# A change to a kernel

A Trainium2 kernel in raw Bass for eight cores. Each change is traced through the code before it is run; then its result is given, and at the end why.

## The reference

~~~python
import math
import jax, jax.numpy as jnp
from jax import lax
import numpy as np
D_MODEL = 2048
BATCH = 4
SEQ = 4096
DEPTH = 1
CHUNK = 64
Q_BLOCK = 128
EPS = 1e-6
NEG_INF = -1e30
ROPE_THETA = 10000.0
MLA_HEADS = 8
Q_LORA = 512
KV_LORA = 256
QK_NOPE = 128
QK_ROPE = 64
V_HEAD = 128
MLA_WIDTH = MLA_HEADS * V_HEAD
FOX_HEADS = 8
FOX_HEAD_DIM = 128
FOX_WIDTH = FOX_HEADS * FOX_HEAD_DIM
MIX_WIDTH = MLA_WIDTH + FOX_WIDTH
IN_SPLITS = (Q_LORA, KV_LORA, QK_ROPE, FOX_WIDTH, FOX_WIDTH, FOX_WIDTH, FOX_HEADS)
IN_DIM = sum(IN_SPLITS)
FFN_HIDDEN = ((8 * D_MODEL // 3 + 255) // 256) * 256
kernel_name = "hybrid_mla_fox_parallel_heads"
def rms_norm(x, g):
    xf = x.astype(jnp.float32)
    y = xf * lax.rsqrt(jnp.mean(xf * xf, axis=-1, keepdims=True) + EPS)
    return y.astype(x.dtype) * g
def apply_rope(x, cos, sin):
    half = x.shape[-1] // 2
    x1, x2 = x[..., :half], x[..., half:]
    return jnp.concatenate([x1 * cos - x2 * sin, x2 * cos + x1 * sin], axis=-1)
def block_attention(q, k, v, scale, causal_unit, log_decay=None):
    B, H, S, _ = q.shape
    dv = v.shape[-1]
    n_blocks = S // Q_BLOCK
    key_unit = jnp.arange(S) // causal_unit
    def one_block(i):
        start = i * Q_BLOCK
        q_i = lax.dynamic_slice_in_dim(q, start, Q_BLOCK, axis=2)
        t = start + jnp.arange(Q_BLOCK)
        s = jnp.einsum('bhqd,bhkd->bhqk', q_i, k).astype(jnp.float32) * scale
        if log_decay is not None:
            c_i = lax.dynamic_slice_in_dim(log_decay, start, Q_BLOCK, axis=2)
            s = s + c_i[..., :, None] - log_decay[..., None, :]
        allowed = key_unit[None, :] <= (t // causal_unit)[:, None]
        s = jnp.where(allowed, s, NEG_INF)
        p = jax.nn.softmax(s, axis=-1).astype(v.dtype)
        return jnp.einsum('bhqk,bhkd->bhqd', p, v)
    out = lax.map(one_block, jnp.arange(n_blocks))
    return out.transpose(1, 2, 0, 3, 4).reshape(B, H, S, dv)
def setup_inputs(seed: int = 0) -> dict:
    key = jax.random.key(seed)
    ks = jax.random.split(key, 20)
    def nrm(k, shape, fan_in):
        return jax.random.normal(k, shape, jnp.float32) * fan_in ** -0.5
    def gain(k, shape):
        return 1.0 + 0.02 * jax.random.normal(k, shape, jnp.float32)
    x = jax.random.normal(ks[0], (BATCH, SEQ, D_MODEL), jnp.float32)
    offset = jax.random.randint(ks[1], (BATCH,), 0, 4096, dtype=jnp.int32)
    positions = (jnp.arange(SEQ, dtype=jnp.int32)[None, :] + offset[:, None]).astype(jnp.int32)
    return {
        "x": x,
        "positions": positions,
        "g_attn_norm": gain(ks[2], (DEPTH, D_MODEL)),
        "w_in": nrm(ks[3], (DEPTH, D_MODEL, IN_DIM), D_MODEL),
        "b_forget": jax.random.uniform(ks[4], (DEPTH, FOX_HEADS), jnp.float32, 1.0, 4.0),
        "g_q_lat": gain(ks[5], (DEPTH, Q_LORA)),
        "w_uq": nrm(ks[6], (DEPTH, Q_LORA, MLA_HEADS * (QK_NOPE + QK_ROPE)), Q_LORA),
        "g_kv_lat": gain(ks[7], (DEPTH, KV_LORA)),
        "w_ukv": nrm(ks[8], (DEPTH, KV_LORA, MLA_HEADS * (QK_NOPE + V_HEAD)), KV_LORA),
        "g_out_mla": gain(ks[9], (DEPTH, MLA_WIDTH)),
        "g_out_fox": gain(ks[10], (DEPTH, FOX_WIDTH)),
        "w_out": nrm(ks[11], (DEPTH, MIX_WIDTH, D_MODEL), MIX_WIDTH),
        "g_ffn_norm": gain(ks[12], (DEPTH, D_MODEL)),
        "w_gate": nrm(ks[13], (DEPTH, D_MODEL, FFN_HIDDEN), D_MODEL),
        "w_up": nrm(ks[14], (DEPTH, D_MODEL, FFN_HIDDEN), D_MODEL),
        "w_down": nrm(ks[15], (DEPTH, FFN_HIDDEN, D_MODEL), FFN_HIDDEN),
        "g_final_norm": gain(ks[16], (D_MODEL,)),
    }
def reference(x, positions, g_attn_norm, w_in, b_forget, g_q_lat, w_uq, g_kv_lat,
              w_ukv, g_out_mla, g_out_fox, w_out, g_ffn_norm, w_gate, w_up, w_down,
              g_final_norm):
    B, S, _ = x.shape
    inv_freq = ROPE_THETA ** (-jnp.arange(0, QK_ROPE, 2, dtype=jnp.float32) / QK_ROPE)
    ang = positions.astype(jnp.float32)[..., None] * inv_freq
    cos = jnp.cos(ang)[:, :, None, :].astype(x.dtype)
    sin = jnp.sin(ang)[:, :, None, :].astype(x.dtype)
    split_idx = list(np.cumsum(IN_SPLITS)[:-1])
    for l in range(DEPTH):
        h = rms_norm(x, g_attn_norm[l])
        proj = h @ w_in[l]
        q_lat, kv_lat, k_rope, fq, fk, fv, f_logit = jnp.split(proj, split_idx, axis=-1)
        q = (rms_norm(q_lat, g_q_lat[l]) @ w_uq[l]).reshape(B, S, MLA_HEADS, QK_NOPE + QK_ROPE)
        q_nope, q_pe = q[..., :QK_NOPE], q[..., QK_NOPE:]
        q_pe = apply_rope(q_pe, cos, sin)
        kv = (rms_norm(kv_lat, g_kv_lat[l]) @ w_ukv[l]).reshape(B, S, MLA_HEADS, QK_NOPE + V_HEAD)
        k_nope, v_mla = kv[..., :QK_NOPE], kv[..., QK_NOPE:]
        k_pe = apply_rope(k_rope[:, :, None, :], cos, sin)
        k_pe = jnp.broadcast_to(k_pe, (B, S, MLA_HEADS, QK_ROPE))
        q_mla = jnp.concatenate([q_nope, q_pe], axis=-1).transpose(0, 2, 1, 3)
        k_mla = jnp.concatenate([k_nope, k_pe], axis=-1).transpose(0, 2, 1, 3)
        v_mla = v_mla.transpose(0, 2, 1, 3)
        o_mla = block_attention(q_mla, k_mla, v_mla, 1.0 / math.sqrt(QK_NOPE + QK_ROPE), CHUNK)
        o_mla = o_mla.transpose(0, 2, 1, 3).reshape(B, S, MLA_WIDTH)
        q_fox = fq.reshape(B, S, FOX_HEADS, FOX_HEAD_DIM).transpose(0, 2, 1, 3)
        k_fox = fk.reshape(B, S, FOX_HEADS, FOX_HEAD_DIM).transpose(0, 2, 1, 3)
        v_fox = fv.reshape(B, S, FOX_HEADS, FOX_HEAD_DIM).transpose(0, 2, 1, 3)
        log_f = jax.nn.log_sigmoid(f_logit.astype(jnp.float32) + b_forget[l].astype(jnp.float32))
        c = jnp.cumsum(log_f.transpose(0, 2, 1), axis=-1)
        o_fox = block_attention(q_fox, k_fox, v_fox, 1.0 / math.sqrt(FOX_HEAD_DIM), 1, c)
        o_fox = o_fox.transpose(0, 2, 1, 3).reshape(B, S, FOX_WIDTH)
        mixed = jnp.concatenate([rms_norm(o_mla, g_out_mla[l]), rms_norm(o_fox, g_out_fox[l])], axis=-1)
        x = x + mixed @ w_out[l]
        h2 = rms_norm(x, g_ffn_norm[l])
        x = x + (jax.nn.silu(h2 @ w_gate[l]) * (h2 @ w_up[l])) @ w_down[l]
    return rms_norm(x, g_final_norm)
~~~

## The kernel

This version passes the check below. Parts that the changes do not touch are left out, as marked.

~~~python
import contextlib
import math
import numpy as np
import concourse.bass as bass
import concourse.mybir as mybir
from concourse.bass_utils import run_bass_kernel_spmd
F32 = mybir.dt.float32
BF16 = mybir.dt.bfloat16
I32 = mybir.dt.int32
U8 = mybir.dt.uint8
AF = mybir.ActivationFunctionType
ALU = mybir.AluOpType
AX = mybir.AxisListType
D = 2048
S = 4096
NB = 32
NO = 16
FF = 5632
NCH = FF // 128
EPS = 1e-6
QSCALE = 1.0 / math.sqrt(192.0)
FSCALE = 1.0 / math.sqrt(128.0)
PI = float(np.pi)
NEG = -1.0e30
ARENA_BYTES = 211968
GROUPED = ("c", "ca", "c2", "c3", "cs", "cq0", "cq1", "pos", "rope", "cb", "cl0", "cl1", "cr0", "cr1", "x0a")
ENGS = ("pe", "act", "dve", "pool", "sp")
class Op:
    __slots__ = ("eng", "fn", "deps", "needed", "count", "dma_sem")
    def __init__(self, eng, fn, dma_sem):
        self.eng = eng
        self.fn = fn
        self.deps = []
        self.needed = False
        self.count = None
        self.dma_sem = dma_sem
def _base(k):
    return k[0] if isinstance(k, tuple) else k
class Prog:
    def __init__(self, nc):
        self.nc = nc
        self.ops = {e: [] for e in ENGS}
        self.state = {}
        self.inherit = {}
        self.touch = {}
        self.last_dma = {}
    def op(self, eng, fn, reads=(), writes=(), dma_sem=None):
        o = Op(eng, fn, dma_sem)
        deps = []
# ... lines 50 to 88 left out
    def emit(self):
# ... lines 90 to 97 left out
        with contextlib.ExitStack() as st:
            sems = {n: st.enter_context(nc.semaphore(n)) for n in all_names}
# ... lines 100 to 138 left out
_DTSZ = {F32: 4, BF16: 2, I32: 4, U8: 1}
class Arena:
    def __init__(self, P, arena_ap):
        self.P = P
        self.a = arena_ap
        self.top = 0
        self.live = []
        self.dead = []
        self.uid = 0
        self.peak = 0
        self.cap = ARENA_BYTES
    def alloc(self, name, shape, dt, parts=128):
        self.uid += 1
        name = "%s#%d" % (name, self.uid)
        n = 1
        for s in shape:
            n *= s
        size = (n * _DTSZ[dt] + 63) // 64 * 64
        off = self.top
        self.top += size
        self.peak = max(self.peak, self.top)
        assert self.top <= self.cap, ("SBUF arena overflow", name, self.top)
        inh = []
        for (nm, o, s) in self.dead:
            if o < off + size and off < o + s:
                inh.extend(self.P.touch.get(nm, {}).values())
        self.P.inherit[name] = inh
        self.live.append((name, off, size))
        v = self.a[0:parts, off:off + n * _DTSZ[dt]].bitcast(dt)
        if len(shape) == 2:
            v = v.rearrange("p (a b) -> p a b", a=shape[0])
        elif len(shape) == 3:
            v = v.rearrange("p (a b c) -> p a b c", a=shape[0], b=shape[1])
        return name, v
    def at(self, name, shape, dt, off):
        self.uid += 1
        name = "%s#%d" % (name, self.uid)
        n = 1
        for s in shape:
            n *= s
        size = n * _DTSZ[dt]
        assert off % 64 == 0 and off + size <= ARENA_BYTES, (name, off, size)
        inh = []
        for (nm, o, s) in self.dead + self.live:
            if o < off + size and off < o + s:
                inh.extend(self.P.touch.get(nm, {}).values())
        self.P.inherit[name] = inh
        self.dead.append((name, off, size))
        v = self.a[:, off:off + size].bitcast(dt)
        if len(shape) == 2:
            v = v.rearrange("p (a b) -> p a b", a=shape[0])
        elif len(shape) == 3:
            v = v.rearrange("p (a b c) -> p a b c", a=shape[0], b=shape[1])
        return name, v
    def mark(self):
        return (self.top, len(self.live))
    def release(self, mark):
        top, nl = mark
        self.dead.extend(self.live[nl:])
        del self.live[nl:]
        self.top = top
def build_program():
    nc = bass.Bass("TRN2", target_bir_lowering=False)
    def din(name, shape, dt=F32):
        return nc.dram_tensor(name, list(shape), dt, kind="ExternalInput").ap()
    xT = din("xT", [8, 128, 16, 512])
    x_own = din("x_own", [S // 2, D])
    pos_d = din("pos", [S], I32)
    w_vf = din("w_vf", [3, 128, 16, 344])
    w_kl = din("w_kl", [128, 16, 384])
    w_ql = din("w_ql", [128, 16, 512])
# ... lines 210 to 233 left out
    out_d = nc.dram_tensor("out", [S // 2, D], F32, kind="ExternalOutput").ap()
    def scratch(name, shape, dt=BF16):
        return nc.dram_tensor(name, list(shape), dt, kind="Internal").ap()
    KTM = scratch("s_ktm", [8, 128, S])
    KTF = scratch("s_ktf", [8, 128, S])
    VM = scratch("s_vm", [S, 1024])
    VF = scratch("s_vf", [S, 1024])
    QTN = scratch("s_qtn", [8, 128, S // 2])
    QTP = scratch("s_qtp", [8, 64, S // 2])
    QTF = scratch("s_qtf", [8, 128, S // 2])
    OTS = scratch("s_ots", [16, 128, S // 2])
    KPE = scratch("s_kpe", [64, S])
    ROPE = scratch("s_rope", [3, 32, S], F32)
    CB = scratch("s_cb", [3, 8, NB, 128])
    KVN = scratch("s_kvn", [8, 128, 2, 512])
    QNT = scratch("s_qnt", [4, 128, 4, 512])
    X1S = scratch("s_x1", [NO, 128, D], F32)
    H2S = scratch("s_h2", [8, 128, 16, 128])
    with contextlib.ExitStack() as es:
        arena_t = es.enter_context(nc.sbuf_tensor("arena", [128, ARENA_BYTES], U8))
        ps_all = es.enter_context(nc.psum_tensor("bank", [128, 4096], F32))[:]
        banks = [ps_all[:, i * 512:(i + 1) * 512] for i in range(8)]
        P = Prog(nc)
        A = Arena(P, arena_t[:])
        BK = [("ps", i) for i in range(8)]
        def bf_bank(i):
            return banks[i][:].bitcast(BF16).rearrange("p (a b) -> p a b", a=8)
        def dma(q, out, in_, reads, writes, sem):
            return P.op(q, lambda e: e.dma_start(out=out, in_=in_), reads=reads, writes=writes, dma_sem=sem)
        def mm(out, lhsT, rhs, start, stop, reads, writes):
            return P.op("pe", lambda e: e.matmul(out, lhsT=lhsT, rhs=rhs, start=start, stop=stop), reads=reads, writes=writes)
        def tr(out, in_, reads, writes):
            return P.op("pe", lambda e: e.transpose(out=out, in_=in_, identity=identb), reads=list(reads) + [k_identb], writes=writes)
        def act(out, in_, func, reads, writes, bias=None, scale=None, accum=None):
            kw = {}
            if bias is not None:
                kw["bias"] = bias
            if scale is not None:
                kw["scale"] = scale
            if accum is not None:
                kw["accum_out"] = accum
            return P.op("act", lambda e: e.activation(out=out, in_=in_, func=func, **kw), reads=reads, writes=writes)
        def amul(out, in_, c, reads, writes):
            return P.op("act", lambda e: e.mul(out=out, in_=in_, mul=c), reads=reads, writes=writes)
        def tcopy(eng, out, in_, reads, writes):
            if eng == "act":
                return P.op("act", lambda e: e.copy(out=out, in_=in_), reads=reads, writes=writes)
            return P.op(eng, lambda e: e.tensor_copy(out=out, in_=in_), reads=reads, writes=writes)
        def tt(eng, out, in0, in1, op, reads, writes):
            return P.op(eng, lambda e: e.tensor_tensor(out=out, in0=in0, in1=in1, op=op), reads=reads, writes=writes)
        def ts(eng, out, in0, s1, s2, op0, op1, reads, writes):
            if s2 is None:
                return P.op(eng, lambda e: e.tensor_scalar(out=out, in0=in0, scalar1=s1, scalar2=None, op0=op0), reads=reads, writes=writes)
            return P.op(eng, lambda e: e.tensor_scalar(out=out, in0=in0, scalar1=s1, scalar2=s2, op0=op0, op1=op1), reads=reads, writes=writes)
        def stt(eng, out, in0, scalar, in1, op0, op1, reads, writes):
            return P.op(eng, lambda e: e.scalar_tensor_tensor(out=out, in0=in0, scalar=scalar, in1=in1, op0=op0, op1=op1), reads=reads, writes=writes)
        def memset(eng, ap, val, writes):
            return P.op(eng, lambda e: e.memset(ap, val), writes=writes)
        def finish():
            P.emit()
            build_program.peak = A.peak
            return nc
# ... lines 296 to 299 left out
        k_hpib, hpib = A.alloc("hpib", [1], F32)
# ... lines 301 to 308 left out
        def rsqrt_mean(ssq_ap, k_ssq, n_feat, out_ap, k_out, width):
            o = cnt_sm[0] % 2
            cnt_sm[0] += 1
            lnv = lnv_all[:, o * 32:o * 32 + width]
            act(lnv, ssq_ap, AF.Ln, [k_ssq, k_epsb], [(k_lnv, o)], bias=epsb, scale=1.0 / n_feat)
            act(out_ap, lnv, AF.Exp, [(k_lnv, o)], [k_out], scale=-0.5)
# ... lines 315 to 318 left out
        k_if, invf = A.alloc("invf", [1], F32)
        k_dlt, dlt = A.alloc("dlt", [2, NO], F32)
        k_gat, gat = A.alloc("gat", [16], F32)
        k_gq, gq = A.alloc("gq", [4], F32)
        k_gkv, gkv = A.alloc("gkv", [2], F32)
# ... lines 324 to 326 left out
        dma("act", dlt, dlt_d.rearrange("p (a n) -> p a n", a=2), [], [k_dlt], "ca")
        dma("act", gq, g_q, [], [k_gq], "ca")
        dma("act", gkv, g_kv, [], [k_gkv], "ca")
        memset("dve", onesb, 1.0, [k_onesb])
        NT = 8
# ... lines 332 to 335 left out
        wvf = wvf.rearrange("p a (k c) -> p a k c", k=16)
        k_wql, wql = A.alloc("wql", [16, 512], BF16)
        off_ql = A.live[-1][1]
        k_wfq, wfq = A.alloc("wfq", [8, 16, 128], BF16)
# ... lines 340 to 351 left out
        k_kst, kst = A.alloc("kst", [4, 512], BF16)
        k_lst, lst = A.alloc("lst", [4, 512], BF16)
        k_fac, fac = A.alloc("fac", [512], F32)
        k_pst, pst = A.alloc("pst", [512], F32)
        k_cs, cs = A.alloc("cs", [512], F32)
        off_fac = A.live[-3][1]
        def rope_tables():
            tb0 = off_fq
            k_pi, pos_i = A.at("pos_i", [1024], I32, tb0)
            k_pf, pos_f = A.at("pos_f", [1024], F32, tb0 + 4096)
            k_t1, t1 = A.at("t1", [1024], F32, tb0 + 8192)
            k_kk, kk_ = A.at("kk", [1024], F32, tb0 + 12288)
            k_cos, cosT = A.at("cosT", [1024], F32, tb0 + 16384)
            k_sin, sinT = A.at("sinT", [1024], F32, tb0 + 20480)
            for q in range(4):
                dma("act", pos_i[q * 32:(q + 1) * 32, :], pos_d[q * 1024:(q + 1) * 1024].partition_broadcast(32), [], [(k_pi, q)], "pos")
            MAGIC = 12582912.0
            C1 = 6.28125
            C2 = 2 * PI - 6.28125
            tcopy("dve", pos_f, pos_i, [(k_pi, q) for q in range(4)], [k_pf])
            ts("dve", pos_f, pos_f, invf, None, ALU.mult, None, [k_pf, k_if], [k_pf])
            ts("dve", t1, pos_f, 1.0 / (2 * PI), MAGIC, ALU.mult, ALU.add, [k_pf], [k_t1])
            ts("dve", kk_, t1, -MAGIC, None, ALU.add, None, [k_t1], [k_kk])
            stt("dve", t1, kk_, -C1, pos_f, ALU.mult, ALU.add, [k_kk, k_pf], [k_t1])
            stt("dve", pos_f, kk_, -C2, t1, ALU.mult, ALU.add, [k_kk, k_t1], [k_pf])
            ts("dve", pos_f, pos_f, -3.1415925, 3.1415925, ALU.max, ALU.min, [k_pf], [k_pf])
            stt("dve", t1, pos_f, -1.0, pos_f, ALU.mult, ALU.max, [k_pf], [k_t1])
            act(cosT, t1, AF.Sin, [k_t1, k_hpib], [k_cos], bias=hpib, scale=-1.0)
            ts("dve", kk_, t1, -PI / 2, None, ALU.add, None, [k_t1], [k_kk])
            stt("dve", t1, kk_, -1.0, kk_, ALU.mult, ALU.max, [k_kk], [k_t1])
            act(sinT, t1, AF.Sin, [k_t1, k_hpib], [k_sin], bias=hpib, scale=-1.0)
            act(kk_, pos_f, AF.Sign, [k_pf], [k_kk])
            tt("dve", sinT, sinT, kk_, ALU.mult, [k_sin, k_kk], [k_sin])
            ts("dve", t1, sinT, -1.0, None, ALU.mult, None, [k_sin], [k_t1])
            for ri, (tl, kt) in enumerate(((cosT, k_cos), (sinT, k_sin), (t1, k_t1))):
                for q in range(4):
                    dma("act", ROPE[ri][:, q * 1024:(q + 1) * 1024], tl[q * 32:(q + 1) * 32, :], [kt], [("ROPE", ri, q)], "rope")
        rope_keys = [("ROPE", ri, q) for ri in range(3) for q in range(4)]
        xst = []
        for c in range(4):
            xst.append(A.at("xst%d" % c, [4, 512], F32, off_fq + 8192 * c))
        for c in range(2):
            xst.append((("xs", c), xs[:, c]))
# ... lines 395 to 398 left out
        def x0_load(t):
            for c in range(4):
                k_, t_ = xst[4 * t + c]
                dma("pool", t_, xT[t][:, c * 4:(c + 1) * 4], [], [k_], "xst%d" % (4 * t + c))
# ... lines 403 to 411 left out
        bkc_ = [0]
        held = set()
        def nbank():
            while bkc_[0] % 7 in held:
                bkc_[0] += 1
            b = bkc_[0] % 7
            bkc_[0] += 1
            return b
        def slot_of(t):
            return t if t < 2 else (t - 1) % 2
        def xbuf(t, c):
            if t < 2:
                return xst[4 * t + c]
            r = c % 2
            return (k_xs, r), xs[:, r]
        def prep_load(t, c):
            k_, t_ = xbuf(t, c)
            dma("sp", t_, xT[t][:, c * 4:(c + 1) * 4], [], [k_], "xs%d" % (c % 2))
        def prep_vec(t, c):
            r = c % 2
            s = slot_of(t)
            kx, xv = xbuf(t, c)
            for kk in range(4):
                k = c * 4 + kk
                ts("dve", hT[:, s, k], xv[:, kk], gat[:, k:k + 1], None, ALU.mult, None, [kx, k_gat], [(k_hT, s, k)])
            xf = xv.rearrange("p a b -> p (a b)")
            act(xf, xf, AF.Square, [kx], [kx])
            x2 = xv.rearrange("p (a b) c -> p a b c", a=2)
            tt("dve", x2[:, 0], x2[:, 0], x2[:, 1], ALU.add, [kx], [kx])
            tt("dve", sq[:, r, 0], xv[:, 0], xv[:, 1], ALU.add, [kx], [(k_sq, r)])
        def prep_pe(t, c):
            r = c % 2
            s = slot_of(t)
            mm(banks[7], onesb, sq[:, r, 0], c == 0, c == 3, [k_onesb, (k_sq, r)], [BK[7]])
            if c == 3:
                act(rbc[:, s], banks[7], AF.Ln, [BK[7], k_epsb], [(k_rbc, s)], bias=epsb, scale=1.0 / D)
                act(rbc[:, s], rbc[:, s], AF.Exp, [(k_rbc, s)], [(k_rbc, s)], scale=-0.5)
        def prep_nat(t):
            s = slot_of(t)
            b = nbank()
            for blk in range(4):
                mm(banks[b][:, blk:blk + 1], rbc[:, s, blk * 128:(blk + 1) * 128], identf[:, 0:1], True, True, [(k_rbc, s), k_identf], [BK[b]])
            tcopy("dve", rnat[:, s], banks[b][:, 0:4], [BK[b]], [(k_rnat, s)])
        def hk(s):
            return [(k_hT, s, k) for k in range(16)]
        sqc = [0]
        def lat_mm(t, w, kws, nch):
            s = slot_of(t)
            bs = []
            for ch in range(nch):
                b = nbank()
                bs.append(b)
                if ch < nch - (nch % 2):
                    held.add(b)
                for k in range(16):
                    mm(banks[b][:, 0:512], w[:, k, ch * 128:(ch + 1) * 128], hT[:, s, k], k == 0, k == 15, [(k_hT, s, k), kws(k)], [BK[b]])
            return bs
        k_zq, zq = k_lst, lst
        def lat_sq(bs):
            for i, b in enumerate(bs):
                act(zq[:, i], banks[b][:, 0:512], AF.Square, [BK[b]], [(k_zq, i)])
        def lat_norm(t, bs, g, k_g, feats, dst, dtag):
            s = slot_of(t)
            nb = len(bs)
            b = nbank()
            for i in range(nb):
                mm(banks[b][:, 0:512], onesb, zq[:, i], i == 0, i == nb - 1, [k_onesb, (k_zq, i)], [BK[b]])
            tt("dve", fac, banks[b][:, 0:512], rbc[:, s], ALU.mult, [BK[b], (k_rbc, s)], [k_fac])
            tt("dve", fac, fac, rbc[:, s], ALU.mult, [k_fac, (k_rbc, s)], [k_fac])
            act(fac, fac, AF.Ln, [k_fac, k_epsb], [k_fac], bias=epsb, scale=1.0 / feats)
            act(fac, fac, AF.Exp, [k_fac], [k_fac], scale=-0.5)
            tt("dve", fac, fac, rbc[:, s], ALU.mult, [k_fac, (k_rbc, s)], [k_fac])
            for i in range(nb):
                stt("dve", lst[:, i], banks[bs[i]][:, 0:512], g[:, i:i + 1], fac, ALU.mult, ALU.mult, [BK[bs[i]], k_g, k_fac], [(k_lst, i)])
            dma("sp", dst, lst[:, 0:nb], [(k_lst, i) for i in range(nb)], [dtag], "lst")
        kc_ = [0]
        def kslot():
            r = kc_[0] % 4
            kc_[0] += 1
            return r
        def u_kl(t):
            cs_load(t)
            bs = lat_mm(t, wkl, lambda k: (k_wkl, k // 4), 3)
            return u_kl2(t, bs)
        def cs_load(t):
            for i, ri in enumerate((0, 0, 2, 1)):
                dma("sp", cs[i * 32:(i + 1) * 32, :], ROPE[ri][:, t * 512:(t + 1) * 512], rope_keys, [(k_cs, i)], "cs")
        def u_kl2(t, bs):
            s = slot_of(t)
            lat_sq(bs[0:2])
            b = bs[2]
            tt("dve", pst[0:64], banks[b][0:64, 0:512], cs[0:64], ALU.mult, [BK[b], (k_cs, 0), (k_cs, 1)], [k_pst])
            tt("dve", fac[0:64], banks[b][64:128, 0:512], cs[64:128], ALU.mult, [BK[b], (k_cs, 2), (k_cs, 3)], [k_fac])
            tt("dve", pst[0:64], pst[0:64], fac[0:64], ALU.add, [k_pst, k_fac], [k_pst])
            r = kslot()
            tt("dve", kst[0:64, r], pst[0:64], rbc[0:64, s], ALU.mult, [k_pst, (k_rbc, s)], [(k_kst, r)])
            dma("sp", KPE[:, t * 512:(t + 1) * 512], kst[0:64, r], [(k_kst, r)], [("KPE", t)], "kst%d" % r)
            return bs
        def u_kln(t, bs):
            lat_norm(t, bs[0:2], gkv, k_gkv, 256, KVN[t], ("KVN", t))
        def u_ql(t):
            bs = lat_mm(t, wql, lambda k: k_wql, 4)
            lat_sq(bs)
            return bs
        def u_qln(t, bs):
            lat_norm(t, bs, gq, k_gq, 512, QNT[t // 2], ("QNT", t // 2))
        vc_ = [0]
        def u_V(t, blk, j):
            s = slot_of(t)
            n = t * 4 + blk
            b = nbank()
            for k in range(16):
                mm(banks[b][:, 0:344], hT[:, s, k, blk * 128:(blk + 1) * 128], wvf[:, j, k], k == 0, k == 15, [(k_hT, s, k), (k_wvf, j)], [BK[b]])
            v = vc_[0] % 4
            vc_[0] += 1
            rs = rnat[:, s, blk:blk + 1]
            w = 344 if j < 2 else 336
            if j == 1:
                ts("dve", vst[:, v, 0:w], banks[b][:, 0:w], rs, None, ALU.mult, None, [BK[b], (k_rnat, s)], [(k_vst, v)])
            else:
                act(vst[:, v, 0:w], banks[b][:, 0:w], AF.Identity, [BK[b], (k_rnat, s)], [(k_vst, v)], scale=rs)
            if j == 2:
                ts("dve", flog[:, n, :], banks[b][:, 336:344], rs, None, ALU.mult, None, [BK[b], (k_rnat, s)], [(k_flog, n)])
            dma("sp", VF[n * 128:(n + 1) * 128, j * 344:j * 344 + w], vst[:, v, 0:w], [(k_vst, v)], [("VF", n, j)], "vst%d" % v)
        def u_K(t, h):
            s = slot_of(t)
            b = nbank()
            for k in range(16):
                mm(banks[b][:, 0:512], wfk[:, h, k], hT[:, s, k], k == 0, k == 15, [(k_hT, s, k), (k_wfk, h)], [BK[b]])
            r = kslot()
            tt("dve", kst[:, r], banks[b][:, 0:512], rbc[:, s], ALU.mult, [BK[b], (k_rbc, s)], [(k_kst, r)])
            dma("sp", KTF[h][:, t * 512:(t + 1) * 512], kst[:, r], [(k_kst, r)], [("KTF", h, t)], "kst%d" % r)
        def u_Q(t, h):
            s = slot_of(t)
            g = t // 2
            b = nbank()
            for k in range(16):
                mm(banks[b][:, 0:512], wfq[:, h, k], hT[:, s, k], k == 0, k == 15, [(k_hT, s, k), (k_wfq, h)], [BK[b]])
            r = kslot()
            stt("dve", kst[:, r], banks[b][:, 0:512], FSCALE, rbc[:, s], ALU.mult, ALU.mult, [BK[b], (k_rbc, s)], [(k_kst, r)])
            dma("sp", QTF[h][:, g * 512:(g + 1) * 512], kst[:, r], [(k_kst, r)], [("QTF", h, g)], "kst%d" % r)
        def kq_units(t):
            st = {}
            u = [lambda: st.__setitem__("kl", u_kl(t)), lambda: u_K(t, 0), lambda: u_kln(t, st["kl"])]
            u += [lambda: u_K(t, 1), lambda: (u_K(t, 2), held.clear())]
            u += [lambda h=h: u_K(t, h) for h in range(3, 8)]
            return u
        def own_units(t):
            st = {}
            u = [lambda: st.__setitem__("ql", u_ql(t)), lambda: u_Q(t, 0), lambda: u_qln(t, st["ql"])]
            u += [lambda: u_Q(t, 1), lambda: (u_Q(t, 2), held.clear())]
            u += [lambda h=h: u_Q(t, h) for h in range(3, 8)]
            return u
        def tile_units(t):
            u = [lambda b=b, j=j: u_V(t, b, j) for b in range(4) for j in range(3)]
            return u + kq_units(t) + (own_units(t) if t % 2 == 0 else [])
        def prep_units(t):
            def both(*fs):
                return lambda: [f(*a) for f, a in fs]
            return [both((prep_load, (t, 0)), (prep_load, (t, 1))),
                    both((prep_vec, (t, 0)), (prep_load, (t, 2))),
                    both((prep_vec, (t, 1)), (prep_load, (t, 3)), (prep_pe, (t, 0))),
                    both((prep_vec, (t, 2)), (prep_pe, (t, 1))),
                    both((prep_vec, (t, 3)), (prep_pe, (t, 2))),
                    both((prep_pe, (t, 3)),),
                    both((prep_nat, (t,)),)]
        def weave(main, side):
            n, m = len(main), len(side)
            j = 0
            for i, f in enumerate(main):
                while j < m and j * n <= i * m:
                    side[j]()
                    j += 1
                f()
            while j < m:
                side[j]()
                j += 1
        def prep_first(t):
            for c in range(4):
                prep_vec(t, c)
                prep_pe(t, c)
            prep_nat(t)
        prep_first(0)
        for b in range(4):
            u_V(0, b, 0)
        prep_first(1)
        rope_tables()
        k_wql, wql = A.at("wql2", [16, 512], BF16, off_ql)
        k_wfq, wfq = A.at("wfq2", [8, 16, 128], BF16, off_fq)
        dma("pool", wql, w_ql, [], [k_wql], "wql")
        for h in range(8):
            dma("pool", wfq[:, h], w_fq[h], [], [(k_wfq, h)], "wfq%d" % h)
        for b in range(4):
            u_V(1, b, 0)
        for j in range(1, 3):
            for t in range(2):
                for b in range(4):
                    u_V(t, b, j)
        for f in kq_units(0):
            f()
        for f in kq_units(1):
            f()
        weave(own_units(0), prep_units(2))
        for t in range(2, NT - 1):
            weave(tile_units(t), prep_units(t + 1))
        lu = tile_units(NT - 1)
        for f in lu[:16]:
            f()
        o_ = off_xs
        k_trif, trif = A.at("trif", [128], F32, o_)
        k_onesf, onesf = A.at("onesf", [128], F32, o_ + 512)
        dma("pool", trif, tri_d, [], [k_trif], "c2")
        dma("pool", onesf, ones_d, [], [k_onesf], "c2")
# ... lines 625 to 644 left out
        for t in range(NT):
            dma("pool", kvn[:, t], KVN[t], [("KVN", t)], [(k_kvn, t)], "wfq%d" % t)
        for g in range(4):
            dma("pool", qnt[:, g], QNT[g], [("QNT", g)], [(k_qnt, g)], "qnt%d" % g)
        for sl in range(2):
            memset("dve", Vb[sl][:, :, 128:130], 1.0, [(kV[sl], "ones")])
# ... lines 651 to 677 left out
        def own_v(ap):
            return ap.rearrange("p (g o i) h -> p g o i h", g=4, o=2)[:, :, 0]
        def oth_v(ap):
            return ap.rearrange("p (g o i) h -> p g o i h", g=4, o=2)[:, :, 1]
        def g4(ap):
            return ap.rearrange("p (g i) h -> p g i h", g=4)
        def c_chain1():
            lflat = lpos.rearrange("p n h -> p (n h)")
            bt, bo = nbank(), nbank()
            mm(banks[bt][:, 0:256], trif, lflat, True, True, [k_trif, k_l], [BK[bt]])
            mm(banks[bo][:, 0:256], onesf, lflat, True, True, [k_onesf, k_l], [BK[bo]])
            tcopy("dve", tbc.rearrange("p n h -> p (n h)"), banks[bo][:, 0:256], [BK[bo]], [k_tb])
            tcopy("dve", negc.rearrange("p n h -> p (n h)"), banks[bt][:, 0:256], [BK[bt]], [k_negc])
            tt("dve", g4(psum_), own_v(tbc), oth_v(tbc), ALU.add, [k_tb], [k_ps])
            memset("dve", Sx[:, 0, :], 0.0, [(k_Sx, 0)])
            for a in range(1, NO):
                tt("dve", Sx[:, a, :], Sx[:, a - 1, :], psum_[:, a - 1, :], ALU.add, [(k_Sx, a - 1), k_ps], [(k_Sx, a)])
            sxk = [(k_Sx, a) for a in range(NO)]
            for o, view, oview in ((0, own_v, oth_v), (1, oth_v, own_v)):
                dv = g4(dlt[:, o, :].unsqueeze(2).broadcast_to([128, NO, 8]))
                tt("dve", view(pre), oview(tbc), dv, ALU.mult, [k_tb, k_dlt], [(k_pre, o)])
                tt("dve", view(pre), view(pre), g4(Sx), ALU.add, [(k_pre, o)] + sxk, [(k_pre, o)])
            tt("dve", negc, negc, pre, ALU.add, [k_negc, (k_pre, 0), (k_pre, 1)], [k_negc])
            for g in range(4):
                tt("dve", biasg[:, g], negc, Sx[:, 4 * g:4 * g + 1, :].broadcast_to([128, NB, 8]), ALU.subtract, [k_negc] + sxk, [(k_bg, g)])
                tt("dve", dg[:, :, 8 * g:8 * g + 8], negc[:, 8 * g:8 * g + 8, :].rearrange("p i h -> p h i"),
                   Sx[:, 4 * g:4 * g + 1, :].broadcast_to([128, 8, 8]).rearrange("p i h -> p h i"), ALU.subtract, [k_negc] + sxk, [(k_dg, g)])
            act(wrel.rearrange("p (g i) h -> p g h i", g=4), dg.rearrange("p h (g o i) -> p g h o i", g=4, o=2)[:, :, :, 0], AF.Exp, [(k_dg, g) for g in range(4)], [k_wr], scale=-1.0)
        def c_chain2():
            for j in range(2):
                b = nbank()
                P.op("pe", lambda e, b=b, j=j: e.transpose(out=banks[b][:, 0:128], in_=dg[:, 4 * j:4 * j + 4].rearrange("p h n -> p (h n)"), identity=identf),
                     reads=[(k_dg, g) for g in range(4)] + [k_identf], writes=[BK[b]])
                tcopy("dve", dgT[:, j], banks[b][:, 0:128], [BK[b]], [(k_dgT, j)])
            dk = [(k_dgT, 0), (k_dgT, 1)]
            tcopy("dve", dp[:, 0], dgT, dk, [(k_dp, 0)])
            tt("dve", dr, dgT, dp[:, 0], ALU.subtract, dk + [(k_dp, 0)], [k_dr])
            tcopy("dve", dp[:, 1], dr, [k_dr], [(k_dp, 1)])
            tt("dve", dr, dr, dp[:, 1], ALU.subtract, [k_dr, (k_dp, 1)], [k_dr])
            tcopy("dve", dp[:, 2], dr, [k_dr], [(k_dp, 2)])
            for part in range(3):
                for j in range(2):
                    dma("sp", CB[part][4 * j:4 * j + 4].rearrange("h n t -> (h n) t"), dp[:, part, j], [(k_dp, part)], [("CB", part, j)], "cb")
        c_chain1()
        for f in lu[16:]:
            f()
        c_chain2()
        o_ = off_fk
        k_cl, cl = A.at("cl", [2, S], BF16, o_)
        k_Q1, QT1 = A.at("QT1", [S // 2], BF16, o_ + 16384)
        k_QP, QP = A.at("QP", [2, S // 2], BF16, o_ + 20480)
# ... lines 729 to 745 left out
        QTs = ((k_Q0, QT0), (k_Q1, QT1))
        dma("sp", gout, g_out.partition_broadcast(128), [], [k_gout], "c12")
        memset("dve", kpeT[64:128, :], 0.0, [(k_kpeT, "z")])
        VM_v = VM.rearrange("(n p) c -> p n c", p=128)
        VF_v = VF.rearrange("(n p) c -> p n c", p=128)
        HORD = list(range(8, 16)) + list(range(8))
# ... lines 752 to 793 left out
        def fbank():
            return 3
        QTP_f = QTP.rearrange("h d t -> (h d) t")
        s2c = [0]
        def sslot():
            r = s2c[0] % 4
            s2c[0] += 1
            return r
        def m_qtab(g):
            t = 2 * g
            k_cq, cq = kcq[g % 2], cqb[g % 2]
            for j, rows in enumerate(((0, 0, 0, 0), (2, 1, 2, 1))):
                for i, ri in enumerate(rows):
                    dma("sp", cq[i * 32:(i + 1) * 32, j], ROPE[ri][:, t * 512:(t + 1) * 512], rope_keys, [(k_cq, j, i)], "cq%d" % (g % 2))
# ... lines 808 to 819 left out
        def m_qn(g, h):
            b = fbank()
            for k in range(4):
                mm(banks[b][:, 0:512], wuqn[:, k, h * 128:(h + 1) * 128], qnt[:, g, k], k == 0, k == 3, [k_wuqn, (k_qnt, g)], [BK[b]])
            r = sslot()
            ts("dve", stg[:, r], banks[b][:, 0:512], QSCALE, None, ALU.mult, None, [BK[b]], [(k_stg, r)])
            dma("sp", QTN[h][:, g * 512:(g + 1) * 512], stg[:, r], [(k_stg, r)], [("QTN", h, g)], "stg%d" % r)
        def m_kn(t, h):
            b = fbank()
            for k in range(2):
                mm(banks[b][:, 0:512], wkn[:, k, h * 128:(h + 1) * 128], kvn[:, t, k], k == 0, k == 1, [k_wkn, (k_kvn, t)], [BK[b]])
            r = sslot()
            tcopy("dve", stg[:, r], banks[b][:, 0:512], [BK[b]], [(k_stg, r)])
            dma("sp", KTM[h][:, t * 512:(t + 1) * 512], stg[:, r], [(k_stg, r)], [("KTM", h, t)], "stg%d" % r)
        def m_v(t, blk, hf):
            n = t * 4 + blk
            v = vs2c[0] % 4
            vs2c[0] += 1
            b = fbank()
            for k in range(2):
                mm(banks[b][:, 0:512], kvn[:, t, k, blk * 128:(blk + 1) * 128], wkv[:, k, hf * 512:(hf + 1) * 512], k == 0, k == 1, [k_wkv, (k_kvn, t)], [BK[b]])
            tcopy("dve", vs2[:, v], banks[b][:, 0:512], [BK[b]], [(k_vs2, v)])
            dma("sp", VM[n * 128:(n + 1) * 128, hf * 512:(hf + 1) * 512], vs2[:, v], [(k_vs2, v)], [("VM", n, hf)], "vs2%d" % v)
# ... lines 843 to 859 left out
        def blk_n(m, ty):
            return (m // 4) * 8 + ty * 4 + m % 4
# ... lines 862 to 929 left out
        def bks(u):
            return [BK[u["slot"] + j] for j in range(len(u["tys"]))]
        def pks(u):
            return [(k_PT, u["pslot"] + j) for j in range(len(u["tys"]))]
        def t_qk(u):
# ... lines 935 to 937 left out
            W = 512 - 128 * u["i"]
# ... lines 939 to 949 left out
        def t_sm(u):
            fox = u["hh"] >= 8
            h = u["hh"] % 8
            W = 512 - 128 * u["i"]
# ... lines 954 to 966 left out
        def nop():
            pass
# ... lines 969 to 1000 left out
            def f1():
                P.op("dve", lambda e, o=rcb[:, gs].unsqueeze(2), i_=osb[:, gs, :, 128:129]: e.reciprocal(out=o, in_=i_), reads=ok, writes=[(k_rcb, gs)])
                tt("dve", of3, osb[:, gs, :, 0:128], rcb[:, gs].unsqueeze(2).broadcast_to([128, 4, 128]), ALU.mult, ok + [(k_rcb, gs)], [k_of])
            def f2():
                tt("dve", obf[:, gs], of3, gout[:, hh * 128:(hh + 1) * 128].unsqueeze(1).broadcast_to([128, 4, 128]), ALU.mult, [k_of, k_gout], [(k_obf, gs)])
            def f3():
                tt("dve", osq, of32, of32, ALU.mult, [k_of], [k_sq2])
            def f4():
                P.op("dve", lambda e, o=ssq_att[:, 4 * g:4 * g + 4, hh]: e.tensor_reduce(out=o, in_=os3, axis=AX.X, op=ALU.add),
                     reads=[k_sq2], writes=[(k_ssa, g, hh)])
            def do_tr():
                for j in range(2):
                    b = ob + j
                    tv = banks[b][:, 320:448].bitcast(BF16).rearrange("p (a d) -> p a d", a=2)
                    for q in range(2):
                        tr(tv[:, q, :], obf[:, gs, 2 * j + q], [(k_obf, gs)], [BK[b]])
                    tcopy("dve", OTh[:, sl, g * 512 + j * 256:g * 512 + (j + 1) * 256], tv.rearrange("p a d -> p (a d)"), [BK[b]], [(k_OTh, sl, g, j)])
                dma("sp", OTS[hh][:, g * 512:(g + 1) * 512], OTh[:, sl, g * 512:(g + 1) * 512], [(k_OTh, sl, g, 0), (k_OTh, sl, g, 1)], [("OTS", hh, g)], "OTh%d_%d" % (sl, g))
# ... lines 1019 to 1024 left out
        def pe_cost(u):
            W = 512 - 128 * u["i"]
            c = 0
            for ty in u["tys"]:
                c += (W / 2.4 + 3) * (1 if u["hh"] >= 8 and not u["dia"] else 2) + (W // 128) * 57
            return c
        def act_cost(u):
            W = 512 - 128 * u["i"]
            return (260 if u["hh"] >= 8 and not u["dia"] else 170) + 0.85 * W * len(u["tys"])
# ... lines 1034 to 1036 left out
        GORD = (3, 0, 2, 1)
# ... lines 1038 to 1052 left out
        def x_load(bi):
            a = GORD[bi // 4] * 4 + bi % 4
            r = bi % 3
            dma("sp", xr[r], x_own[a * 128:(a + 1) * 128, :], [], [(k_xr[r], ct) for ct in range(4)], "xr%d" % r)
        def ot_load(gi):
            g = GORD[gi]
            sl = gi % 2
            if gi < 2:
                k_, t_ = A.at("OTg%d" % sl, [16, 512], BF16, off_kl + 57344 + sl * 20608)
                k_OTg.append(k_)
                OTg.append(t_)
            for i in range(2):
                dma("pool", OTg[sl][:, i * 8:(i + 1) * 8, :], OTS_v[:, i * 8:(i + 1) * 8, g * 512:(g + 1) * 512],
                    [("OTS", c, g) for c in range(i * 8, (i + 1) * 8)], [(k_OTg[sl], i)], "OTg%d_%d" % (sl, i))
        gcount = [0]
        fi, credit, flast = 0, 0.0, -2
        U = len(units)
# ... lines 1070 to 1120 left out
        NG = NCH // 4
        def gu_load(c):
            for j, wv in enumerate((w_gate, w_up)):
                sl = 2 * (c % 3) + j
                cc = c % NCH
                dma("pool", wgu[sl], wv[cc], [], [k_w[sl]], "wgu%d" % sl)
# ... lines 1127 to 1142 left out
        def norm2(bi):
            r, s_ = bi % 3, bi % 2
            xk = [(k_xr[r], ct) for ct in range(4)]
            dma("sp", X1S[bi], xr[r], xk, [("X1S", bi)], "x1s%d" % r)
            act(hn2[:, s_], xr[r], AF.Square, xk, [(k_hn2, s_), (k_ss2, bi)], accum=ss2[:, bi:bi + 1])
            rsqrt_mean(ss2[:, bi:bi + 1], (k_ss2, bi), D, rs2[:, bi:bi + 1], (k_rs2, bi), 1)
            stt("dve", hn2[:, s_], xr[r], rs2[:, bi:bi + 1], gffn, ALU.mult, ALU.mult, xk + [(k_rs2, bi), k_gffn, (k_hn2, s_)], [(k_hn2, s_)])
            if bi + 3 < NO:
                x_load(bi + 3)
# ... lines 1152 to 1190 left out
        def wd_load(c):
            cc = c % NCH
            dma("pool", wd[:, c % 8, :], w_down[cc * 128:(cc + 1) * 128, :], [], [(k_wd, c % 8)], "wd%d" % (c % 8))
# ... lines 1194 to 1205 left out
        def down(cs_, i):
            for ct in range(4):
                bk = ((6, 7) + ((0, 1), (2, 3), (4, 5))[ucnt[0] % 3])[dcnt[0] % 4]
                dcnt[0] += 1
                for ci, c in enumerate(cs_):
                    ga = (c // 4) % 2
                    mm(banks[bk], aT[:, ga, c % 4, i * 128:(i + 1) * 128], wd[:, c % 8, ct * 512:(ct + 1) * 512], ci == 0, ci == len(cs_) - 1,
                       [(k_aT, ga, c % 4, i // 4), (k_wd, c % 8)], [BK[bk]])
                xs_ = x1[:, i, ct * 512:(ct + 1) * 512]
                tt("dve", xs_, banks[bk], xs_, ALU.add, [BK[bk], (k_x1, i, ct)], [(k_x1, i, ct)])
        def final(tg, i):
            bi = tg * 8 + i
            xk = [(k_x1, i, ct) for ct in range(4)]
            act(sq5, x1[:, i, :], AF.Square, xk, [k_sq5, (k_ss3, bi)], accum=ss3[:, bi:bi + 1])
            rsqrt_mean(ss3[:, bi:bi + 1], (k_ss3, bi), D, rs3[:, bi:bi + 1], (k_rs3, bi), 1)
        def final2(tg, i):
            bi = tg * 8 + i
            a = GORD[bi // 4] * 4 + bi % 4
            xk = [(k_x1, i, ct) for ct in range(4)]
            stt("dve", x1[:, i, :], x1[:, i, :], rs3[:, bi:bi + 1], gfin, ALU.mult, ALU.mult, xk + [(k_rs3, bi), k_gfin], xk)
            dma("sp", out_d[a * 128:(a + 1) * 128, :], x1[:, i, :], xk, [("out", a)], "xo%d" % i)
        def x1_load(tg, after=()):
            for i in range(8):
                dma("sp", x1[:, i, :], X1S[tg * 8 + i], [("X1S", tg * 8 + i)] + list(after), [(k_x1, i, ct) for ct in range(4)], "xo%d" % i)
# ... lines 1230 to 1259 left out
def own_blocks(par):
    r = []
    for j in range(8):
        r += [4 * j, 4 * j + 3] if par == 0 else [4 * j + 1, 4 * j + 2]
    return r
def key_order(par):
    ow, ot = own_blocks(par), own_blocks(1 - par)
    r = []
    for g in range(4):
        r += ow[4 * g:4 * g + 4] + ot[4 * g:4 * g + 4]
    return r
# ... lines 1271 to 1285 left out
    invf = (10000.0 ** (-np.arange(0, 64, 2, dtype=np.float32) / 64)).astype(np.float32)
# ... lines 1287 to 1295 left out
_NC_CACHE = {}
def _kmaj(w):
    k = w.shape[0] // 128
    return np.ascontiguousarray(w.reshape(k, 128, w.shape[1]).transpose(1, 0, 2))
def _heads(w):
    return np.ascontiguousarray(w.reshape(16, 128, 8, 128).transpose(2, 1, 0, 3))
def _chunks(w):
    return np.ascontiguousarray(w.reshape(16, 128, NCH, 128).transpose(2, 1, 0, 3))
# ... lines 1304 to 1351 left out
~~~

## The check

Each version is built for the chip and then run in the instruction-level simulator with its race detector on. The run must end, and the outputs must be finite and agree with the reference within bounds. A version can fail by a data race, a semaphore race, a deadlock, NaN or inf, wrong values, a read of memory that it has not written, or a refusal by the build. The simulator fills memory that was never written with NaN and refuses most reads of bytes that still belong to an earlier tile.

## Change 1, to the kernel above

~~~diff
--- before.py
+++ after.py
@@ -355,7 +355,7 @@
         k_pst, pst = A.alloc("pst", [512], F32)
         k_cs, cs = A.alloc("cs", [512], F32)
         off_fac = A.live[-3][1]
-        def rope_tables():
+        def rope_stages():
             tb0 = off_fq
             k_pi, pos_i = A.at("pos_i", [1024], I32, tb0)
             k_pf, pos_f = A.at("pos_f", [1024], F32, tb0 + 4096)
@@ -364,28 +364,34 @@
             k_cos, cosT = A.at("cosT", [1024], F32, tb0 + 16384)
             k_sin, sinT = A.at("sinT", [1024], F32, tb0 + 20480)
             for q in range(4):
-                dma("act", pos_i[q * 32:(q + 1) * 32, :], pos_d[q * 1024:(q + 1) * 1024].partition_broadcast(32), [], [(k_pi, q)], "pos")
+                dma("sp", pos_i[q * 32:(q + 1) * 32, :], pos_d[q * 1024:(q + 1) * 1024].partition_broadcast(32), [], [(k_pi, q)], "pos")
             MAGIC = 12582912.0
             C1 = 6.28125
             C2 = 2 * PI - 6.28125
-            tcopy("dve", pos_f, pos_i, [(k_pi, q) for q in range(4)], [k_pf])
-            ts("dve", pos_f, pos_f, invf, None, ALU.mult, None, [k_pf, k_if], [k_pf])
-            ts("dve", t1, pos_f, 1.0 / (2 * PI), MAGIC, ALU.mult, ALU.add, [k_pf], [k_t1])
-            ts("dve", kk_, t1, -MAGIC, None, ALU.add, None, [k_t1], [k_kk])
-            stt("dve", t1, kk_, -C1, pos_f, ALU.mult, ALU.add, [k_kk, k_pf], [k_t1])
-            stt("dve", pos_f, kk_, -C2, t1, ALU.mult, ALU.add, [k_kk, k_t1], [k_pf])
-            ts("dve", pos_f, pos_f, -3.1415925, 3.1415925, ALU.max, ALU.min, [k_pf], [k_pf])
-            stt("dve", t1, pos_f, -1.0, pos_f, ALU.mult, ALU.max, [k_pf], [k_t1])
-            act(cosT, t1, AF.Sin, [k_t1, k_hpib], [k_cos], bias=hpib, scale=-1.0)
-            ts("dve", kk_, t1, -PI / 2, None, ALU.add, None, [k_t1], [k_kk])
-            stt("dve", t1, kk_, -1.0, kk_, ALU.mult, ALU.max, [k_kk], [k_t1])
-            act(sinT, t1, AF.Sin, [k_t1, k_hpib], [k_sin], bias=hpib, scale=-1.0)
-            act(kk_, pos_f, AF.Sign, [k_pf], [k_kk])
-            tt("dve", sinT, sinT, kk_, ALU.mult, [k_sin, k_kk], [k_sin])
-            ts("dve", t1, sinT, -1.0, None, ALU.mult, None, [k_sin], [k_t1])
-            for ri, (tl, kt) in enumerate(((cosT, k_cos), (sinT, k_sin), (t1, k_t1))):
-                for q in range(4):
-                    dma("act", ROPE[ri][:, q * 1024:(q + 1) * 1024], tl[q * 32:(q + 1) * 32, :], [kt], [("ROPE", ri, q)], "rope")
+            def r0():
+                tcopy("dve", pos_f, pos_i, [(k_pi, q) for q in range(4)], [k_pf])
+                ts("dve", pos_f, pos_f, invf, None, ALU.mult, None, [k_pf, k_if], [k_pf])
+                ts("dve", t1, pos_f, 1.0 / (2 * PI), MAGIC, ALU.mult, ALU.add, [k_pf], [k_t1])
+                ts("dve", kk_, t1, -MAGIC, None, ALU.add, None, [k_t1], [k_kk])
+            def r1():
+                stt("dve", t1, kk_, -C1, pos_f, ALU.mult, ALU.add, [k_kk, k_pf], [k_t1])
+                stt("dve", pos_f, kk_, -C2, t1, ALU.mult, ALU.add, [k_kk, k_t1], [k_pf])
+                ts("dve", pos_f, pos_f, -3.1415925, 3.1415925, ALU.max, ALU.min, [k_pf], [k_pf])
+                stt("dve", t1, pos_f, -1.0, pos_f, ALU.mult, ALU.max, [k_pf], [k_t1])
+            def r2():
+                act(cosT, t1, AF.Sin, [k_t1, k_hpib], [k_cos], bias=hpib, scale=-1.0)
+                ts("dve", kk_, t1, -PI / 2, None, ALU.add, None, [k_t1], [k_kk])
+                stt("dve", t1, kk_, -1.0, kk_, ALU.mult, ALU.max, [k_kk], [k_t1])
+            def r3():
+                act(sinT, t1, AF.Sin, [k_t1, k_hpib], [k_sin], bias=hpib, scale=-1.0)
+                act(kk_, pos_f, AF.Sign, [k_pf], [k_kk])
+            def r4():
+                tt("dve", sinT, sinT, kk_, ALU.mult, [k_sin, k_kk], [k_sin])
+                ts("dve", t1, sinT, -1.0, None, ALU.mult, None, [k_sin], [k_t1])
+                for ri, (tl, kt) in enumerate(((cosT, k_cos), (sinT, k_sin), (t1, k_t1))):
+                    for q in range(4):
+                        dma("sp", ROPE[ri][:, q * 1024:(q + 1) * 1024], tl[q * 32:(q + 1) * 32, :], [kt], [("ROPE", ri, q)], "rope")
+            return [r0, r1, r2, r3, r4]
         rope_keys = [("ROPE", ri, q) for ri in range(3) for q in range(4)]
         xst = []
         for c in range(4):
@@ -436,6 +442,9 @@
                 ts("dve", hT[:, s, k], xv[:, kk], gat[:, k:k + 1], None, ALU.mult, None, [kx, k_gat], [(k_hT, s, k)])
             xf = xv.rearrange("p a b -> p (a b)")
             act(xf, xf, AF.Square, [kx], [kx])
+        def prep_add(t, c):
+            r = c % 2
+            kx, xv = xbuf(t, c)
             x2 = xv.rearrange("p (a b) c -> p a b c", a=2)
             tt("dve", x2[:, 0], x2[:, 0], x2[:, 1], ALU.add, [kx], [kx])
             tt("dve", sq[:, r, 0], xv[:, 0], xv[:, 1], ALU.add, [kx], [(k_sq, r)])
@@ -470,7 +479,7 @@
         def lat_sq(bs):
             for i, b in enumerate(bs):
                 act(zq[:, i], banks[b][:, 0:512], AF.Square, [BK[b]], [(k_zq, i)])
-        def lat_norm(t, bs, g, k_g, feats, dst, dtag):
+        def lat_norm_a(t, bs, feats):
             s = slot_of(t)
             nb = len(bs)
             b = nbank()
@@ -480,6 +489,9 @@
             tt("dve", fac, fac, rbc[:, s], ALU.mult, [k_fac, (k_rbc, s)], [k_fac])
             act(fac, fac, AF.Ln, [k_fac, k_epsb], [k_fac], bias=epsb, scale=1.0 / feats)
             act(fac, fac, AF.Exp, [k_fac], [k_fac], scale=-0.5)
+        def lat_norm_b(t, bs, g, k_g, dst, dtag):
+            s = slot_of(t)
+            nb = len(bs)
             tt("dve", fac, fac, rbc[:, s], ALU.mult, [k_fac, (k_rbc, s)], [k_fac])
             for i in range(nb):
                 stt("dve", lst[:, i], banks[bs[i]][:, 0:512], g[:, i:i + 1], fac, ALU.mult, ALU.mult, [BK[bs[i]], k_g, k_fac], [(k_lst, i)])
@@ -508,13 +520,17 @@
             dma("sp", KPE[:, t * 512:(t + 1) * 512], kst[0:64, r], [(k_kst, r)], [("KPE", t)], "kst%d" % r)
             return bs
         def u_kln(t, bs):
-            lat_norm(t, bs[0:2], gkv, k_gkv, 256, KVN[t], ("KVN", t))
+            lat_norm_a(t, bs[0:2], 256)
+        def u_klm(t, bs):
+            lat_norm_b(t, bs[0:2], gkv, k_gkv, KVN[t], ("KVN", t))
         def u_ql(t):
             bs = lat_mm(t, wql, lambda k: k_wql, 4)
             lat_sq(bs)
             return bs
         def u_qln(t, bs):
-            lat_norm(t, bs, gq, k_gq, 512, QNT[t // 2], ("QNT", t // 2))
+            lat_norm_a(t, bs, 512)
+        def u_qlm(t, bs):
+            lat_norm_b(t, bs, gq, k_gq, QNT[t // 2], ("QNT", t // 2))
         vc_ = [0]
         def u_V(t, blk, j):
             s = slot_of(t)
@@ -553,14 +569,14 @@
         def kq_units(t):
             st = {}
             u = [lambda: st.__setitem__("kl", u_kl(t)), lambda: u_K(t, 0), lambda: u_kln(t, st["kl"])]
-            u += [lambda: u_K(t, 1), lambda: (u_K(t, 2), held.clear())]
-            u += [lambda h=h: u_K(t, h) for h in range(3, 8)]
+            u += [lambda: u_K(t, 1), lambda: u_klm(t, st["kl"]), lambda: u_K(t, 2), lambda: (u_K(t, 3), held.clear())]
+            u += [lambda h=h: u_K(t, h) for h in range(4, 8)]
             return u
         def own_units(t):
             st = {}
             u = [lambda: st.__setitem__("ql", u_ql(t)), lambda: u_Q(t, 0), lambda: u_qln(t, st["ql"])]
-            u += [lambda: u_Q(t, 1), lambda: (u_Q(t, 2), held.clear())]
-            u += [lambda h=h: u_Q(t, h) for h in range(3, 8)]
+            u += [lambda: u_Q(t, 1), lambda: u_qlm(t, st["ql"]), lambda: u_Q(t, 2), lambda: (u_Q(t, 3), held.clear())]
+            u += [lambda h=h: u_Q(t, h) for h in range(4, 8)]
             return u
         def tile_units(t):
             u = [lambda b=b, j=j: u_V(t, b, j) for b in range(4) for j in range(3)]
@@ -569,10 +585,12 @@
             def both(*fs):
                 return lambda: [f(*a) for f, a in fs]
             return [both((prep_load, (t, 0)), (prep_load, (t, 1))),
-                    both((prep_vec, (t, 0)), (prep_load, (t, 2))),
-                    both((prep_vec, (t, 1)), (prep_load, (t, 3)), (prep_pe, (t, 0))),
+                    both((prep_vec, (t, 0)),),
+                    both((prep_add, (t, 0)), (prep_vec, (t, 1)), (prep_load, (t, 2))),
+                    both((prep_add, (t, 1)), (prep_load, (t, 3)), (prep_pe, (t, 0))),
                     both((prep_vec, (t, 2)), (prep_pe, (t, 1))),
-                    both((prep_vec, (t, 3)), (prep_pe, (t, 2))),
+                    both((prep_add, (t, 2)), (prep_vec, (t, 3))),
+                    both((prep_add, (t, 3)), (prep_pe, (t, 2))),
                     both((prep_pe, (t, 3)),),
                     both((prep_nat, (t,)),)]
         def weave(main, side):
@@ -589,24 +607,24 @@
         def prep_first(t):
             for c in range(4):
                 prep_vec(t, c)
+                prep_add(t, c)
                 prep_pe(t, c)
             prep_nat(t)
         prep_first(0)
         for b in range(4):
             u_V(0, b, 0)
         prep_first(1)
-        rope_tables()
+        rst = rope_stages()
         k_wql, wql = A.at("wql2", [16, 512], BF16, off_ql)
+        dma("pool", wql, w_ql, [], [k_wql], "wql")
+        vlist = [(1, b, 0) for b in range(4)] + [(t, b, j) for j in range(1, 3) for t in range(2) for b in range(4)]
+        for vi, (t, b, j) in enumerate(vlist):
+            u_V(t, b, j)
+            if vi % 3 == 2 and rst:
+                rst.pop(0)()
         k_wfq, wfq = A.at("wfq2", [8, 16, 128], BF16, off_fq)
-        dma("pool", wql, w_ql, [], [k_wql], "wql")
         for h in range(8):
             dma("pool", wfq[:, h], w_fq[h], [], [(k_wfq, h)], "wfq%d" % h)
-        for b in range(4):
-            u_V(1, b, 0)
-        for j in range(1, 3):
-            for t in range(2):
-                for b in range(4):
-                    u_V(t, b, j)
         for f in kq_units(0):
             f()
         for f in kq_units(1):
@@ -615,7 +633,7 @@
         for t in range(2, NT - 1):
             weave(tile_units(t), prep_units(t + 1))
         lu = tile_units(NT - 1)
-        for f in lu[:16]:
+        for f in lu[:17]:
             f()
         o_ = off_xs
         k_trif, trif = A.at("trif", [128], F32, o_)
@@ -719,7 +737,7 @@
                 for j in range(2):
                     dma("sp", CB[part][4 * j:4 * j + 4].rearrange("h n t -> (h n) t"), dp[:, part, j], [(k_dp, part)], [("CB", part, j)], "cb")
         c_chain1()
-        for f in lu[16:]:
+        for f in lu[17:]:
             f()
         c_chain2()
         o_ = off_fk
~~~

### Trace

**Step 1. Hunks in order.**
- H1: `rope_tables` becomes `rope_stages`. The `A.at` names stay at `off_fq`. The "pos" and "rope" DMAs move from queue `act` to `sp`, and the compute is cut into r0..r4.
- H2: `prep_vec` loses its two adds to a new `prep_add` (buffers `xs`/`xst`, `sq[:, r, 0]`).
- H3: `lat_norm` splits into `lat_norm_a` (fac up to Exp) and `lat_norm_b` (fac*rbc, `lst`, store). `u_klm` and `u_qlm` are new.
- H4: `kq_units`/`own_units` have 11 units instead of 10, and `held.clear()` comes after head 3.
- H5: `prep_units` has 9 entries instead of 7.
- H6: `prep_first` calls `prep_add`.
- H7: the rope stages run between `u_V` calls, and the `wfq2` view and its loads move behind them.
- H8: `lu[:16]` and `lu[16:]` become 17.

**Step 2. Are all rope stages emitted, and before their readers?** `vlist` has 4 + 2*2*4 = 20 entries. The test `vi % 3 == 2` holds at vi = 2, 5, 8, 11, 14, 17. r0 to r4 pop at 2, 5, 8, 11, 14, and at 17 `rst` is empty, which `and rst` guards. The first reader of ROPE is `cs_load(0)` inside `kq_units(0)`, after the loop. Every key ("ROPE", ri, q) has a writer by then. The order of `vlist` equals the old V order.

**Step 3. Stage contents.** Joined end to end, r0..r4 give the old sequence of operations. Between stages only `u_V` runs. It touches `hT`, `wvf`, `vst`, `flog`, `rnat` and banks, and none of pos_f, t1, kk, cosT or sinT. t1 has a new value in r2 after `act(cosT, t1, ...)` has read it. Both ops carry `k_t1`, so the write-after-read is declared. `kk_` read by DVE and then written by Sign carries `k_kk` in both. The values stand.

**Step 4. Does the overlay at `off_fq` remain ordered?** xst0..3 cover off_fq to off_fq+32768, and the rope tiles cover off_fq to off_fq+24576. `rope_stages()` calls `A.at` after both `prep_first` calls, so its `inh` collects the xst touches, the pool loads among them. Could wfq2 now overwrite live rope tiles? Its `A.at("wfq2", ...)` sits after the loop, when r4 and its 12 stores have already been traced, so `P.touch` of cosT, sinT and t1 includes the stores. Had the view stayed at the old place, those touches would be missing. The moved line closes this. wql2 at `off_ql` occupies 16*512*2 = 16384 bytes, ending at off_fq where the next alloc begins, so its earlier load does not reach the rope tiles.

**Step 5. Change of queue to sp.** `cs_load` reads ROPE on sp, and the ROPE stores now also issue from sp. The Trainium skill (DMA: Bandwidth & Descriptors) says two DMAs on one queue are not ordered without a wait on the first one's completion semaphore. Does the tracker put such a wait between two sp DMAs? Lines of `op` and `emit` are left out. The printed code has the same pattern elsewhere: `norm2` stores `X1S[bi]` on sp and `x1_load` reads it back on sp with key ("X1S", ...). That path goes through the same `dma` helper, and the base version was run with a race detector. The ROPE store and `rope_keys` likewise declare write and read keys, so the same dependency applies. The pos loads are read by DVE through four keys.

**Step 6. Grouped semaphores.** "pos" carries 4 DMAs (4*16 = 64) and "rope" 12 (192). Each set is still issued in one contiguous burst from one queue, and no other DMA uses either name. r0 waits for all four pos keys; each `cs_load` lists all 12 rope keys. The counts are the old ones.

**Step 7. Can sp stall in a cycle?** The pos DMAs wait on ops traced before them. The rope stores wait on the DVE and ACT work of r4 or earlier. VF stores behind them may be delayed, and `u_V` then waits for a `vst` slot. Those producers on DVE/ACT are traced after r4, so nothing in r4 depends on them. Each wait points backwards in trace order.

**Step 8. `prep_units` buffers.** For t >= 2, `xbuf` gives xs slot c % 2. The order is: load0, load1; vec0; add0, vec1, load2; add1, load3, pe0; vec2, pe1; add2, vec3; add3, pe2; pe3; nat. Does load2 overwrite slot 0 before add0 reads it? add0 is first in the same entry. load3 into slot 1 follows add1. vec2 and vec3 follow their loads. For `sq`, add0 writes slot 0, pe0 reads it, then add2 overwrites. add1 writes slot 1, pe1 reads it, then add3 overwrites. pe2 follows add2 and pe3 follows add3. Bank 7 runs c = 0, 1, 2, 3 with start at 0 and stop at 3, and `nbank` never returns 7. `weave` drains all nine entries.

**Step 9. Split norm: fac and lst.** Between `lat_norm_a` and `lat_norm_b` runs one head unit (K1 or Q1) plus possible prep units. u_K writes `kst` and reads `rbc[:, s]`; prep writes the other slot (t=2 goes to slot 1 while own_units(0) uses 0; t+1 against t alternates afterwards). Only `u_kl2` and `lat_norm_a` write fac otherwise, and neither lies in that gap. `zq` is `lst`: its squares are read by the ones matmuls in part a, then part b writes lst under the same keys.

**Step 10. Latent banks.** For q, four of the seven banks are held and three remain; for kl, two are held. The third kl bank is consumed in `u_kl2` at once. Part b reads `banks[bs[i]]` after K1, while `held` still has them, because `clear()` waits until after head 3. For q, the head units up to head 3 and lat_norm_a's bank rotate over the three free ones. The own units of an even tile start after the kq clear, so both sets never add up. No bank is handed out while its latent is unread.

**Step 11. The cut at 17.** tile_units(7) is 12 V + kl(12), K0(13), kln(14), K1(15), klm(16), K2(17), K3, K4..K7 = 23 entries. `lu[:17]` ends with klm, so ("KVN", 7) has its writer before `dma("pool", kvn[:, t], KVN[t], ...)`. fac has been read for the last time too. `c_chain1` takes two banks with two held, as before. QNT's last store is in tile 6.

**Step 12. Remaining checks.** `prep_first` calls vec, add, pe per c, equal to the old body. The new closures take t, c, bs and feats explicitly; `x2` uses the `xv` fetched in `prep_add`. No new tile is allocated, and no operand changes engine apart from the DMA issuers, for which SP is legal.

**Step 13. Weighing.** No place yields a fault. The riskiest new access is the wfq2 load over the rope tiles while the late sp stores still read them, closed by the `A.at("wfq2", ...)` line after the `vlist` loop. Next is the same-queue ROPE store and load, closed by the declared keys with the tracker's unseen body as the remaining doubt. The forecast is that the version passes.

Verdict before the run: it passes the check (chance of passing: 90 in 100).

### Result

The version passed the check. It also gave the right result on a Trainium2 chip.

## Why change 1 passed

A near version produced NaN or inf:

~~~text
NonfiniteError: s_kvn has 131072 nan elements, 100%
~~~

From that version to this one:

~~~diff
--- before.py
+++ after.py
@@ -634,5 +634,5 @@
             weave(tile_units(t), prep_units(t + 1))
         lu = tile_units(NT - 1)
-        for f in lu[:16]:
+        for f in lu[:17]:
             f()
         o_ = off_xs
@@ -738,5 +738,5 @@
                     dma("sp", CB[part][4 * j:4 * j + 4].rearrange("h n t -> (h n) t"), dp[:, part, j], [(k_dp, part)], [("CB", part, j)], "cb")
         c_chain1()
-        for f in lu[16:]:
+        for f in lu[17:]:
             f()
         c_chain2()
~~~

The place that the near version breaks is the cut of `lu`. Splitting the latent norm moved the KVN store out of `u_kln` into `u_klm`. `tile_units(NT - 1)` is 12 V units, then kl at index 12, K0 at 13, `u_kln` at 14, K1 at 15 and `u_klm` at 16. `for f in lu[:17]` therefore traces the store to `KVN[7]` before the loop `dma("pool", kvn[:, t], KVN[t], [("KVN", t)], ...)`, and that declared key has a writer.

In the near version `lu[:16]` stops after K1. The load of `KVN[7]` is traced first, so no earlier write stands behind its key, and `lu[16:]` stores only afterwards. The message says `s_kvn has 131072 nan elements, 100%`. One slice, `[128, 2, 512]`, holds exactly 131072 elements, so it is likely tile 7's; the message names no tile. The second 17 keeps the remainder starting where the first part ends, so `u_klm` runs once.

The deciding rule is read from how the printed code declares its keys: a dependency reaches back only to writes already traced. The check's statement that unwritten memory holds NaN explains the symptom. The body of `op` is not printed, but the message agrees with this reading. The near version on a chip: not run.

The trace in hindsight. The forecast was right. Step 11 decided it: it counts 23 entries, puts `u_klm` at index 16 and ties the cut at 17 to ("KVN", 7). The near run confirms that step. Step 5 rested on the left-out bodies of `op` and `emit`, inferring a completion wait between sp DMAs from the X1S pattern; the pass in the simulator and the right result on the chip agree with that, without printing the wait. Step 13 named the `wfq2` overlay as riskiest; the order there is right, but the near run shows the cut of `lu` to be the place that did break.

To carry over. When a unit in a list is split in two, recount every fixed slice of that list and check that the half holding the store is still traced before the load that reads it back.
